# A change to a kernel

A Trainium2 kernel in Tile. Each change is traced through the code before it is run; then its result is given, and at the end why.

## The inputs

From the reference program:

~~~python
D_MODEL = 1024
BATCH = 1
SEQ = 1024
DEPTH = 1
PLE_DIM = 256
D_RG = D_MODEL // 2
RG_BLOCKS = 8
RG_BLOCK = D_RG // RG_BLOCKS
CONV_WIDTH = 4
RG_C = 8.0
D_HG = D_MODEL // 2
HG_HEAD_DIM = 128
HG_HEADS = D_HG // HG_HEAD_DIM
HG_CHUNK = 64
D_MIX = D_RG + D_HG
D_IN = 2 * D_RG + 4 * D_HG
EPS = 1e-6
DEPTH_2 = 2
CHUNK = 64
Q_BLOCK = 128
N_A = DEPTH_2 // 2
N_B = DEPTH_2 - N_A
ALPHA = (2.0 * DEPTH_2) ** 0.25
BETA = (8.0 * DEPTH_2) ** -0.25
A_HEAD_DIM = 64
A_HEADS = D_MODEL // A_HEAD_DIM
LORA_W = 64
LORA_A = 64
LORA_G = 128
GN_EPS = 64e-5
B_HEAD_DIM = 64
B_HEADS = D_MODEL // (2 * B_HEAD_DIM)
SUBLN_EPS = 1e-5
REL_BUCKETS = 32
REL_MAX_DIST = 128
D_FF = 4 * D_MODEL
LN_EPS = 1e-5
_drawn_inputs = setup_inputs
def setup_inputs(seed=0):
    out = dict(first_inputs(seed))
    for name, value in second_inputs(seed + 1).items():
        if name != "x":
            out[name + "_2"] = value
    return out
def setup_inputs(seed=0):
    import zlib
    import numpy as np
    out = dict(_drawn_inputs(seed))
    spreads = {}
    factors = {'rg_ba': 8.0,
     'rg_bx': 7.06,
     'hg_lb': 8.0,
     'ple_norm_w': 3.186,
     'b_ple_gate': 3.121,
     'a_w1_2': 8.0,
     'a_w2_2': 8.0,
     'a_a0_2': 7.095,
     'a_k_k_2': 6.255,
     'a_k_a_2': 5.414,
     'a_lnx_g_2': 5.913,
     'a_lnx_b_2': 8.0,
     'b_subln_g_2': 5.21}
    for name, (base, spread) in spreads.items():
        noise = np.random.default_rng([zlib.crc32(name.encode()), seed]).standard_normal(out[name].shape)
        drawn = base * np.exp(spread * noise) if base else spread * noise
        out[name] = __import__('jax').numpy.asarray(drawn.astype(out[name].dtype))
    for name, factor in factors.items():
        out[name] = (out[name] * factor).astype(out[name].dtype)
    return out
~~~

## The kernel

This version passes the check below. Parts that the changes do not touch are left out, as marked.

~~~python
import math
from contextlib import ExitStack
import concourse.bass as bass
from concourse import mybir
F32 = mybir.dt.float32
F32R = mybir.dt.float32r
I32 = mybir.dt.int32
AF = mybir.ActivationFunctionType
ALU = mybir.AluOpType
AX = mybir.AxisListType
PSUM = bass.MemoryType.PSUM
DRAM = bass.MemoryType.DRAM
# ... lines 13 to 37 left out
        self.a, self.na, self.b, self.n, self.at = a, na, b, na + nb, {}
# ... lines 39 to 42 left out
        self.at[tag] = i + 1
        return (self.a if i % self.n < self.na else self.b).tile(shape, dtype, tag=tag, **kw)
class Net:
# ... lines 46 to 50 left out
    def pool(self, ctx, name, bufs, side="left", space=None):
# ... lines 52 to 83 left out
        hi = wp.tile([P, nk, n], F32R, tag="wh", name="wh")
        lo = wp.tile([P, nk, n], F32R, tag="wl", name="wl")
# ... lines 86 to 90 left out
                raw = wp.tile([P, kk, width], F32, tag="wr", name="wr", bufs=self.wraw)
# ... lines 92 to 96 left out
    def mm3(self, ps, wl, xr, ks, first=True, last=True):
        nc = self.nc
        n = len(ks)
        for i, k in enumerate(ks):
            ah, al = wl(k)
            bh, bl = xr(k)
# ... lines 103 to 111 left out
            ps = pp.tile([P, 512], F32, tag="ax", name="psT", bufs=self.axb)
# ... lines 113 to 149 left out
    def stage1(self, yh, yl):
        nc, t = self.nc, self.t
        with ExitStack() as ctx:
# ... lines 153 to 158 left out
            with ExitStack() as c2:
                xp = self.pool(c2, "x1", 2)
                nw = self.rowvec(xp, t["norm_mix_w"][0], "nmw")
                for h in range(2):
                    ssq = xp.tile([P, 4], F32, name="ssq")
                    xs = []
                    for i in range(4):
# ... lines 166 to 170 left out
                        xs.append(x)
# ... lines 172 to 174 left out
                    for i in range(4):
                        m = 4 * h + i
                        self.stt(xs[i], xs[i], rs[:, i : i + 1], nw, ALU.mult, ALU.mult)
                        def put(g, ps, m=m):
                            self.split(uh[:, 4 * g : 4 * g + 4, cols(m)], ul[:, 4 * g : 4 * g + 4, cols(m)], ps)
                        self.tok_to_feat(pp, xs[i], put)
# ... lines 181 to 293 left out
            pr = pp.tile([P, 512], F32, tag="ax", name="pr")
            nc.tensor.matmul(out=pr, lhsT=self.gw["rg_wa"][:, j], rhs=y, start=True, stop=True)
            pi = pp.tile([P, 512], F32, tag="ax", name="pi")
# ... lines 297 to 368 left out
            pv = pp.tile([P, 512], F32, tag="ax", name="pv")
# ... lines 370 to 390 left out
            pk = pp.tile([P, 512], F32, tag="ax", name="pk")
# ... lines 392 to 395 left out
            psc = pp.tile([P, 512], F32, tag="ax", name="psc")
# ... lines 397 to 403 left out
            pds = [pp.tile([P, 512], F32, tag="ax", name="pd") for b in range(2)]
# ... lines 405 to 417 left out
            po = pp.tile([P, 512], F32, tag="ax", name="po")
# ... lines 419 to 437 left out
            py = pp.tile([P, 512], F32, tag="ax", name="py")
# ... lines 439 to 457 left out
            pt = ep.tile([P, 2, T], F32, name="pt")
# ... lines 459 to 461 left out
                ps = pp.tile([P, 512], F32, tag="ax", name="psp")
# ... lines 463 to 536 left out
    def stage3a(self, cx, xf, abd, vd, wkv):
        nc, t = self.nc, self.t
        with ExitStack() as ctx:
# ... lines 540 to 544 left out
            kp = self.pool(ctx, "ks", NK)
# ... lines 546 to 562 left out
                raw = wp.tile([P, D], F32, tag="wr", name="lraw", bufs=2)[:48]
# ... lines 564 to 567 left out
                    raw = wp.tile([P, D], F32, tag="wr", name="lraw", bufs=2)
# ... lines 569 to 581 left out
                    m = mp.tile([P, 2, H2], F32R, tag="lm", name="lm")
# ... lines 583 to 588 left out
                raw = wp.tile([P, NK, n], F32, tag="wr", name="lraw", bufs=2)
                nc.sync.dma_start(out=raw, in_=t[nm][0].rearrange("(k p) f -> p k f", p=P))
                wh = wp.tile([P, NK, P], F32R, tag="lwh", name="lwh", bufs=1)
# ... lines 592 to 601 left out
            def steps_mix(i, h, dst):
                return [lambda k=k: dst.append(mix1(i, k, h, "m")) for k in range(NK)]
            def unit_v(nh, q):
                return self.unit(wp, t["a_w_v_2"][0], 2 * q * P, 2, [512 * nh], 512)
            def steps_v(h, xv, first=None):
                t0 = h * H2
                st = {"w": first}
                def step(nh, q):
                    if q == 0:
                        st["ps"] = [pp.tile([P, 512], F32, tag="ax", name="psv") for _ in range(4)]
                    ps = st["ps"]
                    wh, wl = st.pop("w", None) or unit_v(nh, q)
                    for m in range(4):
                        self.mm3(
                            ps[m],
                            lambda k: (xv[2 * q + k][0][:, cols(m)], xv[2 * q + k][1][:, cols(m)]),
                            lambda k: (wh[:, k], wl[:, k]), range(2), q == 0, q == 3,
                        )
                        if q == 3:
                            v = wk.tile([P, 512], F32, tag="wk", name="v")
                            v3 = v.rearrange("p (b j n) -> p b j n", b=2, n=64)
                            nc.scalar.copy(out=v3, in_=ps[m].rearrange("p (j b n) -> p b j n", b=2, n=64))
                            nc.sync.dma_start(
                                out=vd[t0 + m * P : t0 + m * P + P, :, 256 * nh : 256 * nh + 256],
                                in_=v.rearrange("p (b x) -> p b x", b=2),
                            )
                return [lambda nh=nh, q=q: step(nh, q) for nh in range(2) for q in range(4)]
# ... lines 629 to 633 left out
            def steps_k(xk, ks, n16):
                st = {}
                def step(f):
                    if f == 0:
                        st["pn"] = pp.tile([P, 512], F32, tag="lo", name="pn", bufs=1)[:48]
                    pn = st["pn"]
                    p = dense("a_w_k_2", f, xk)
                    kr = kp.tile([P, 512], F32, tag="kr", name="kr")
                    nc.scalar.copy(out=kr, in_=p)
                    sq = wk.tile([P, 512], F32, tag="wk", name="sq")
                    self.act(sq, p, AF.Square, scale=self.vec["a_k_k_2"][:, f : f + 1])
                    w = self.heads[:, 14 - 2 * f : 62 - 2 * f]
                    nc.tensor.matmul(out=pn, lhsT=w, rhs=sq, start=f == 0, stop=f == NK - 1)
                    ks.append(kr)
                    if f == NK - 1:
                        s, y, a = (wk.tile([P, 512], F32, tag="wk", name=n)[:48] for n in ("s16", "y16", "a16"))
                        self.ts(s, pn, 1e-24, ALU.max)
                        self.newton(y, a, s)
                        yr = lp.tile([48, 512], F32R, tag="n16", name="n16")
                        nc.scalar.copy(out=yr, in_=y)
                        self.tt(yr[32:48], y[32:48], yr[32:48].bitcast(F32), ALU.subtract)
                        n16.append(yr)
                return [lambda f=f: step(f) for f in range(NK)]
            def steps_wa(h, out):
                st = {}
                def step(i, k):
                    if k == 0:
                        st["ps"] = pp.tile([P, 512], F32, tag="lo", name="psl", bufs=1)
                        st["w"] = lora_w(("a_w1_2", "a_a1_2")[i], 64)
                    ps = st["ps"]
                    lora1(ps, st["w"], (1, 4)[i], h, k, k == 0, k == NK - 1)
                    if k == NK - 1:
                        x = wk.tile([P, H2], F32, tag="wk", name="sx")
                        self.act(x, ps, (AF.Tanh, AF.Copy)[i])
                        xh = lp.tile([P, H2], F32R, tag=f"th{i}", name="th")
                        if i == 0:
                            out.append(lp.tile([P, H2], F32R, tag="tl", name="tl"))
                        out.append(xh)
                        r = slice(64 * i, 64 * i + 64)
                        nc.scalar.copy(out=xh, in_=x)
                        self.tt(out[0][r], x[r], xh[r].bitcast(F32), ALU.subtract)
                return [lambda i=i, k=k: step(i, k) for i in range(2) for k in range(NK)]
            def steps_g(h):
                st = {}
                def step(k):
                    if k == 0:
                        st["ps"] = pp.tile([P, 512], F32, tag="lo", name="psl", bufs=1)
                        st["w"] = lora_w("a_g1_2", 128)
                    lora1(st["ps"], st["w"], 5, h, k, k == 0, k == NK - 1)
                    if k == NK - 1:
                        g = wk.tile([P, H2], F32, tag="wk", name="g")
                        self.sigmoid(g, st["ps"])
                        self.split(self.sgh[:, half(h)], self.sgl[:, half(h)], g)
                return [lambda k=k: step(k) for k in range(NK)]
            def steps_r(h, xr, ks, n16, la):
                tail = []
                def step(f):
                    if f < NK:
                        ps = self.time_mix_pe(pp, f, n16[0], la, cst)
                        pr = dense("a_w_r_2", f, xr)
                    if len(tail) > 1 or f >= NK:
                        self.time_mix_bonus(pp, *tail.pop(0))
                    if f < NK:
                        tail.append(self.time_mix(wk, mp, f, h, pr, ks[f], ps, cst, abd))
                return [lambda f=f: step(f) for f in range(NK + 2)]
            def weave(main, *sides):
                for i, s in enumerate(main):
                    for sd in sides:
                        for z in sd[len(sd) * i // len(main) : len(sd) * (i + 1) // len(main)]:
                            z()
                    s()
            def solves(q):
                kw = {"tag": "mm", "bufs": 3} if q else {"tag": "ax"}
                s = w.solve(q, lambda name: pp.tile([P, 512], F32, name=name, **kw))
                return s["scores"] + s["start"] + s["subs"] + s["finish"]
            xs = {"k": [], "v": []}
            first = unit_v(0, 0)
            weave(steps_mix(3, 0, xs["v"]))
            consts()
            ks, n16, la, xr = [], [], [], []
            weave(steps_v(0, xs["v"], first), steps_mix(2, 0, xs["k"]), steps_wa(0, la))
            weave(steps_k(xs["k"], ks, n16), steps_mix(0, 0, xr), steps_g(0))
            cx.close()
            w = wkv()
            xs = {"k": [], "v": []}
            mixes = steps_mix(2, 1, xs["k"])
            weave(steps_r(0, xr, ks, n16, la), mixes[:3])
# ... lines 721 to 728 stand in the diff
        self.ts(y.bitcast(I32), x.bitcast(I32), -0.5, ALU.mult, MAGIC, ALU.add)
        for _ in range(3):
            self.tt(a, x, y, ALU.mult)
            self.stt(a, a, -0.5, y, ALU.mult, ALU.mult)
            self.stt(y, a, 1.5, y, ALU.add, ALU.mult)
    def time_mix_pe(self, pp, f, n16, la, cst):
        nc = self.nc
        tl = la[0]
        ps = []
        for b in range(2):
            r = slice(64 * b, 64 * b + 64)
            w = cst["w2"][b]
            p = pp.tile([P, 512], F32, tag="ax", name="psl2")
            nc.tensor.matmul(out=p, lhsT=w[:, cols(f)], rhs=la[1 + b], start=True, stop=False)
            nc.tensor.matmul(out=p, lhsT=w[r, cols(f)], rhs=tl[r], start=False, stop=True)
            ps.append(p)
        pn = pp.tile([P, 512], F32, tag="ax", name="pnb")
        nc.tensor.matmul(out=pn, lhsT=cst["b48"][:, f], rhs=n16, start=True, stop=True)
        return ps[0], ps[1], pn
    def time_mix(self, wk, mp, f, h, pr, kr, ps, cst, abd):
        nc = self.nc
        pw, pa, pn = ps
        hv = cst["hv"]
        def tmp(name):
            return wk.tile([P, 512], F32, tag="wk", name=name)
        def v3(x):
            return x.rearrange("p (c n) -> p c n", n=64)
        fc = slice(f, f + 1)
        sg = tmp("sg")
        self.sigmoid(sg, pw, hv[:, 0, fc])
        ta = tmp("ta")
        self.act(ta, pa, AF.Tanh, scale=0.5, bias=hv[:, 1, fc])
        kk = tmp("kk")
        self.stt(kk, kr, self.vec["a_k_k_2"][:, fc], pn, ALU.mult, ALU.mult)
        cs = tmp("cs")
        art = wk.tile([P, 8, 2, 64], F32, tag="ab", name="art", bufs=2)
        bkt = mp.tile([P, 2, H2], F32R, tag="lm", name="bkt").bitcast(F32)
        bkt = bkt.rearrange("p a b -> p (a b)").rearrange("p (c a x) -> p c a x", a=2, x=64)
        nc.vector.tensor_tensor_scan(out=cs, data0=self.scan, data1=sg, initial=0.0, op0=ALU.mult, op1=ALU.add)
        pt = wk.tile([P, 8, 65], F32, tag="pt", name="pt", bufs=2)
        nc.gpsimd.memset(pt[:, :, 0:1], 1.0)
        self.act(pt[:, :, 1:65], v3(cs), AF.Exp, scale=-WDEC)
        ip = sg
        self.act(ip, cs, AF.Exp, scale=WDEC)
        nc.scalar.copy(out=self.pc[:, f, 8 * h : 8 * h + 8], in_=pt[:, :, 64])
        aa, rr, bb, kt = art[:, :, 0], art[:, :, 1], bkt[:, :, 0], bkt[:, :, 1]
        self.tt(aa, v3(kk), pt[:, :, 0:64], ALU.mult)
        self.stt(kk, ta, 1.0, kk, ALU.add, ALU.mult)
        self.act(ta, ta, AF.Identity, scale=hv[:, 2, fc], bias=hv[:, 3, fc])
        self.stt(bb, v3(kk), -0.5, v3(ip), ALU.mult, ALU.mult)
        self.tt(ta, kr, ta, ALU.mult)
        self.tt(kt, v3(ta), v3(ip), ALU.mult)
        self.tt(rr, v3(pr), pt[:, :, 1:65], ALU.mult)
        pd = ip
        self.tt(v3(pd), rr, kt, ALU.mult)
        for n, x in enumerate((art, bkt)):
            nc.sync.dma_start(out=abd[n, f * P : f * P + P, 8 * h : 8 * h + 8], in_=x)
        return f, h, pd, cst
    def time_mix_bonus(self, pp, f, h, pd, cst):
        nc = self.nc
        pb = pp.tile([P, 512], F32, tag="ax", name="pb")
        for m in range(4):
            nc.tensor.matmul(out=pb[:, 2 * m : 2 * m + 2], lhsT=pd[:, cols(m)], rhs=cst["rk"][:, f], start=True, stop=True)
        nc.scalar.copy(
            out=self.bonus[:, 4 * h : 4 * h + 4, 2 * f : 2 * f + 2], in_=pb[:, 0:8].rearrange("p (m n) -> p m n", n=2)
        )
    def stage3b(self, abd, vd, yod, wkv):
        nc, t = self.nc, self.t
        NC, GQ = T // 64, wkv.GQ
        with ExitStack() as ctx:
            mp = [self.pool(ctx, "merge0", 1), None]
            gps = [None] + [self.pool(ctx, f"grp{i}", 1) for i in (1, 2)]
            wkv.op = self.pool(ctx, "off", 2)
            gps[0] = self.pool(ctx, "grp0", 1)
            gp = self.pool(ctx, "grp", 2)
            mp[1] = self.pool(ctx, "merge1", 1)
            qp = self.pool(ctx, "seq", 2)
            gn = self.pool(ctx, "gn", 1)
            ep = self.pool(ctx, "epi", 2)
            lp = self.pool(ctx, "lnx", 1)
# ... lines 809 to 882 left out
        lo, hi = slice(0, 64), slice(64, 128)
# ... lines 884 to 1058 left out
    def tail(self, fx, wa, srcd, pre, pd, w, resd, ln1, w1, w2, ln2, outd, feats):
# ... lines 1060 to 1064 left out
        with ExitStack() as ctx:
# ... lines 1066 to 1072 left out
            wp = Ring(wa, 3, self.pool(ctx, "wmb", 2), 2)
# ... lines 1074 to 1176 left out
        lm = sp.tile([P, 256], F32, name="lm")
# ... lines 1178 to 1208 left out
    def attention(self, ctx, cx, fx, wa, pd, stripd, kqd, fxd, w, resd):
        nc, t = self.nc, self.t
        xh, xl = fx
        with ExitStack() as c2:
# ... lines 1213 to 1222 left out
            def project(u, h, pool, tag):
                src, d, sc = ((t["b_w_kv_2"], 0, 1.0), (t["b_w_q_2"][0], 2, 0.125))[u // 8]
                r = slice(u % 8 * P, u % 8 * P + P)
                if h == 0:
                    ws[u] = self.unit(wa, src, 0, NK, [r.start], P)
# ... lines 1228 to 1240 left out
            def value(p, m):
                if m == 0:
                    vst["u"] = [self.unit(wa, t["b_w_kv_2"], H2 * n, 4, [D + 256 * p], 256) for n in range(2)]
# ... lines 1244 to 1303 left out
            def part(q, m):
                if m == 0:
                    wst["u"] = self.unit(wa, w, 0, 4, [256 * q], 256)
# ... lines 1307 to 1317 left out
        lo, hi = slice(0, 64), slice(64, 128)
# ... lines 1319 to 1389 left out
                pt = ek.tile([P, NT, P], F32, tag="pt", name="pt")
# ... lines 1391 to 1451 left out
    def run(self, out):
# ... lines 1453 to 1488 left out
        wa = self.pool(ctx, "wma", 3)
        c4 = ExitStack()
        fx = self.feat_pool(c4)
        self.tail(
            fx, wa, yod, None, None, t["a_w_o_2"][0], x1d, (lng[0, 0], lnb[0, 0]),
# ... lines 1494 to 1496 left out
        fx, X = self.attention(ctx, c4, fx, wa, pd, stripd, kqd, fxd, t["b_w_o_2"][0], x3d)
        self.tail(
            fx, wa, None, X, pd, t["b_w_o_2"][0], x3d, (lng[1, 0], lnb[1, 0]),
# ... lines 1500 to 1507 left out
        self.lo = (slice(0, 32), slice(64, 96))
# ... lines 1509 to 1513 left out
        keys, lo, hi = self.keys, self.lo, self.hi
# ... lines 1515 to 1551 left out
            X = sp.tile([P, 32, 32], F32, tag="sx", name="sx")[:nb]
# ... lines 1553 to 1577 left out
        nc, lo, hi, GQ = self.nc, self.lo, self.hi, self.GQ
# ... lines 1579 to 1588 left out
        nc, lo, hi = self.nc, self.lo, self.hi
# ... lines 1590 to 1619 left out
    same = (i[:, None] // 64) == (i[None, :] // 64)
# ... lines 1621 to 1660 left out
~~~

## The check

Each version is built for the chip and then run in the instruction-level simulator with its race detector on. The run must end, and the outputs must be finite and agree with the reference within bounds. A version can fail by a data race, a semaphore race, a deadlock, NaN or inf, wrong values, a read of memory that it has not written, or a refusal by the build. The simulator fills memory that was never written with NaN and refuses most reads of bytes that still belong to an earlier tile. Tile gives a tile its slot at its first write; tiles of one tag take their slots in the order in which the code first writes them, while other ready work may be reordered; a deadlock over slots is found when the kernel is built.

## Change 1, to the kernel above

~~~diff
--- before.py
+++ after.py
@@ -721,8 +721,9 @@
             for z in mixes[3:]:
                 z()
             ks, n16, la, xr = [], [], [], []
-            weave(steps_k(xs["k"], ks, n16), steps_mix(3, 1, xs["v"]), steps_g(1), solves(0))
-            weave(steps_v(1, xs["v"]), steps_mix(0, 1, xr), steps_wa(1, la), [lambda: None] * 40 + solves(1))
+            wa, no = steps_wa(1, la), lambda: None
+            weave(steps_k(xs["k"], ks, n16), steps_mix(3, 1, xs["v"]), wa, solves(0))
+            weave(steps_v(1, xs["v"]), steps_mix(0, 1, xr), steps_g(1), [no] * 20 + solves(1))
             weave(steps_r(1, xr, ks, n16, la))
         return w
     def newton(self, y, a, x):
~~~

### Trace

1. The diff has one hunk, inside `stage3a`, in the second half (h = 1).
   - A new line binds `wa, no = steps_wa(1, la), lambda: None`. This only builds a list of 16 closures.
   - The `steps_k` weave now carries `wa` where `steps_g(1)` stood. Tags touched: `lo` (PSUM, `bufs=1`), `wk`, `lm`, `th0`, `th1`, `tl`, and the weight tags of `lora_w`.
   - The `steps_v` weave now carries `steps_g(1)` where `steps_wa(1, la)` stood.
   - The padding before `solves(1)` goes from 40 to 20 entries.

2. The name `wa` is local here. The later code reads `la` through `steps_r(1, xr, ks, n16, la)`, and `la` is the fresh list bound by `ks, n16, la, xr = [], [], [], []` just above. `out` still receives `tl`, `th0`, `th1` in that order, so `la[0]`, `la[1]`, `la[2]` in `time_mix_pe` keep their meaning.

3. Weave arithmetic: `D_MODEL = 1024` gives NK = 8 with P = 128, so `steps_k` has 8 main steps. `wa` has 2 × 8 = 16 entries, and the slice `sd[16*i//8 : 16*(i+1)//8]` gives two per main step, called before `s()`.
   - i = 0: wa (0,0), (0,1), then k-step f = 0.
   - i = 3: wa (0,6), (0,7), then f = 3.
   - i = 4: wa (1,0), (1,1), then f = 4.
   - i = 7: wa (1,6), (1,7), then f = 7.

4. Order on `lo`, one slot. wa (0,0) starts `psl` number 0; f = 0 starts `pn`; wa (1,0) starts `psl` number 1. First writes therefore come as psl0, pn, psl1, each needing the previous one's release.

5. Can pn get its slot after psl0? psl0 ends at wa (0,7), where `self.act(x, ps, ...)` reads it into a `wk` tile. At that point sq0, sq1 and sq2 precede that x on `wk`, and they wait for the pn matmuls. That needs at least four `wk` slots at once. The slot count of `wk` is in left-out lines. The earlier weave with `steps_g(0)` holds sq0 to sq6 before `g` is written at i = 7, while pn waits behind that `psl`, so eight slots were already demanded there and granted. This part closes.

6. Can psl1 get its slot after pn? pn is released only after its last reader, `self.ts(s, pn, 1e-24, ALU.max)`, in f = 7. That reader needs the matmul with `stop=f == NK - 1`, whose operand is sq7, written by `self.act(sq, p, AF.Square, ...)` from `sq = wk.tile([P, 512], F32, tag="wk", name="sq")`. So psl1 cannot be written until sq7 has been written and multiplied.

7. Where does sq7 stand on `wk`? At i = 7 the side runs first. wa (1,7) executes `x = wk.tile([P, H2], F32, tag="wk", name="sx")` and `self.act(x, ps, (AF.Tanh, AF.Copy)[i])`; only then does `s()` run f = 7 and write sq7. Same pool, same tag: x1 must have its first write before sq7 has its own.

8. The chain closes on itself. The first write of x1 reads the finished psl1. psl1 needs the `lo` slot, held by pn until the `ts`. The `ts` needs the f = 7 matmul, which needs sq7. sq7 comes after x1 in the `wk` order. Free `wk` slots do not break this, since first-write order within a tag is fixed, and reordering other ready work does not help: no member of the ring is ready.

9. Did the earlier arrangement contain the same ring? With `steps_g` (8 entries, one per main step) its `psl` is first written ahead of `pn` at i = 0, so `g` at i = 7 needs nothing from pn, and sq7 follows freely. With `steps_wa` beside `steps_v`, no `pn` stands between the two `psl` tiles, and v-steps do not use `lo`. Neither had the ring; the exchange introduces it.

10. The `steps_v` weave after the change: `steps_g(1)` has one `psl`, and `g` needs only its own eight `lora1` calls. On the printed lines no cycle arises there. The padding affects only when `solves(1)` interleaves; `w.solve` is largely left out, so nothing is decided from it.

11. Weighing: the ring x1 → psl1 → pn → sq7 → x1 follows from the `bufs=1` of `lo` and the order on `wk`, and it holds on every schedule. It would be met while slots are assigned at build, before any simulated value exists. The forecast is a deadlock found by the build.

Verdict before the run: it deadlocks (chance of passing: 4 in 100).

### Result

The version deadlocked.

~~~text
DeadlockException: Deadlock detected!
Tile pt_8652 (needed by I-8653, InstMemset from kernel.py::770) is waiting for a slot of tag 'pt' (without tag= or offset=, a tile's tag is its name) of pool 'wk3b' (bufs=2); all of that tag's slots are held by pt_8516, pt_8581.
Tile psl_7564 (needed by I-7577, InstMatmult from kernel.py::103) is waiting for a slot of tag 'lo' of pool 'ps3None' (bufs=1); all of that tag's slots are held by pn_7299.
Tile lwh_7879 (needed by I-7881, InstTensorCopy from kernel.py::70) is waiting for a slot of tag 'lwh' (without tag= or offset=, a tile's tag is its name) of pool 'w3' (bufs=1); all of that tag's slots are held by lwh_7567.
Tile lm_7645 (needed by I-7646, InstTensorCopy from kernel.py::70) is waiting for a slot of tag 'lm' (without tag= or offset=, a tile's tag is its name) of pool 'lmix' (bufs=2); all of that tag's slots are held by lm_7574, lm_7583.
Tile psv_8232 (needed by I-8242, InstMatmult from kernel.py::103) is waiting for a slot of tag 'ax' of pool 'ps3ax' (bufs=4); all of that tag's slots are held by psv_7892, psv_7893, psv_7894, psv_7895.
Tile wr_8476 (needed by I-8477, InstDMACopy from kernel.py::93) is waiting for a slot of tag 'wr' (without tag= or offset=, a tile's tag is its name) of pool 'w3' (bufs=2); all of that tag's slots are held by lraw_7877, wr_8426.
Tile wh_8424 (needed by I-8428, InstTensorCopy from kernel.py::70) is waiting for a slot of tag 'wh' (without tag= or offset=, a tile's tag is its name) of pool 'w3' (bufs=3); all of that tag's slots are held by wh_8236, wh_8296, wh_8356.
Tile sx_10683 (needed by I-10685, InstMemset from kernel.py::1555) is waiting for a slot of tag 'sx' (without tag= or offset=, a tile's tag is its name) of pool 'solve' (bufs=1); all of that tag's slots are held by sx_9701.
If the tiles on a line above must be live at the same time, raise bufs= for their tag or give some of them another tag.
[cut]
~~~

## Trying a fix

Steps 6 to 8 found the ring: `psl_7564` lacks the one `lo` slot, held by `pn_7299`, whose end needs sq7, behind x1 on `wk`. A repair can let the second lora sum run beside `pn`; an `ax` slot keeps the exchanged weaves, and `ps3ax` has four.

~~~diff
--- before.py
+++ after.py
@@ -659,5 +659,6 @@
                 def step(i, k):
                     if k == 0:
-                        st["ps"] = pp.tile([P, 512], F32, tag="lo", name="psl", bufs=1)
+                        kw = {"tag": "ax"} if h and i else {"tag": "lo", "bufs": 1}
+                        st["ps"] = pp.tile([P, 512], F32, name="psl", **kw)
                         st["w"] = lora_w(("a_w1_2", "a_a1_2")[i], 64)
                     ps = st["ps"]
~~~

The second sum no longer waits for `pn`, so x1 can be written before sq7 and the ring opens. No bank is added. It takes one `ax` slot beside `solves(0)`, leaving three, the number that `solves(1)` has on `mm`. It ends before the `psv` tiles need four. The risk lies in the left-out `dense`, likely on `mm`, and in the shortened padding, which the first fault may have hidden. A pass is the more likely end. Chance of passing: 82 in 100.

The patched version passed the check.

The run confirms that with the second `psl` on `ax` the ring is gone and that the check finds no second fault behind it; the patched version was not run on a chip. The patch cures the fault for the check and keeps both exchanged weaves and the shorter padding. It gives up one of four `ax` slots to that sum while it lives. That `dense` uses `mm` was a guess at left-out lines, and the pass does not prove it.

## Why change 1 failed

The deciding rule is the one given for Tile: tiles of one tag are first written in the order in which the code writes them. Free `wk` slots therefore cannot let sq7 pass x1. Before the change, the one `psl` of `steps_g(1)` came ahead of `pn`, and both `psl` tiles of `steps_wa(1, la)` came after `pn` had ended, so no `psl` stood between the start of `pn` and its last reader.

On a chip. The build stops while the instructions are being ordered, so no program exists and nothing reaches a chip.

The trace in hindsight. The forecast was right. Steps 6 to 8 hold and decided it. The message confirms the `lo` link; the `wk` link rests on the ordering rule, since no printed line of the message shows it, and the pass after moving only the second `psl` agrees with it. Step 5's slot count rests on a left-out pool size, inferred from the passing kernel. Step 10 leaves `w.solve` undecided; the patched version keeps the 20 entries of padding and passes, so the shorter padding does not deadlock there.

To carry over. When interleaved step lists are swapped between weaves, list the first writes on every single-slot tag and on each shared tag, and check that no tile waits, directly or through the tiles it is computed from, for a release whose reader needs a tile that comes later on the waiting tile's own tag.
